# A change to a kernel

A Trainium2 kernel in raw Bass. Each change is traced through the code before it is run; then its result is given, and at the end why.

## The inputs

From the reference program:

~~~python
D_MODEL = 1024
BATCH = 1
SEQ = 512
DEPTH = 1
PLE_DIM = 256
MIX_WIDTH = D_MODEL
ATTN_WIDTH = MIX_WIDTH // 2
CONV_WIDTH = MIX_WIDTH - ATTN_WIDTH
V_DIM = 64
NOPE_DIM = 64
ROPE_DIM = 32
N_ATTN_HEADS = ATTN_WIDTH // V_DIM
Q_RANK = D_MODEL // 4
KV_RANK = D_MODEL // 4
N_CONV_GROUPS = 8
CONV_K = 3
IN_COLS = Q_RANK + KV_RANK + ROPE_DIM + 3 * CONV_WIDTH
D_FF = ((8 * D_MODEL // 3 + 255) // 256) * 256
ROPE_THETA = 10000.0
Q_BLOCK = 128
EPS = 1e-6
DEPTH_2 = 2
CHUNK = 64
N_MIXERS = 2
RET_HEADS = 4
RET_DK = D_MODEL // RET_HEADS
RET_DV = 2 * RET_DK
RET_QK = RET_HEADS * RET_DK
RET_VW = RET_HEADS * RET_DV
ROPE_BASE = 10000.0
ATT_HEADS = 16
ATT_DH = D_MODEL // ATT_HEADS
PAST_CHUNKS = 8
BAND_PAST = PAST_CHUNKS * CHUNK
BAND = (PAST_CHUNKS + 1) * CHUNK
MAX_REL = 256
REL_TABLE = MAX_REL + CHUNK
D_FF_2 = 4 * D_MODEL
_drawn_inputs = setup_inputs
def setup_inputs(seed=0):
    out = dict(first_inputs(seed))
    for name, value in second_inputs(seed + 1).items():
        if name != "x":
            out[name + "_2"] = value
    return out
def setup_inputs(seed=0):
    import zlib
    import numpy as np
    out = dict(_drawn_inputs(seed))
    spreads = {}
    factors = {'ple_norm': 3.065,
     'mix_norm_g_2': 4.024,
     'ret_gn_g_2': 8.0,
     'att_rel_bias_2': 8.0,
     'mlp_norm_g_2': 3.259}
    for name, (base, spread) in spreads.items():
        noise = np.random.default_rng([zlib.crc32(name.encode()), seed]).standard_normal(out[name].shape)
        drawn = base * np.exp(spread * noise) if base else spread * noise
        out[name] = __import__('jax').numpy.asarray(drawn.astype(out[name].dtype))
    for name, factor in factors.items():
        out[name] = (out[name] * factor).astype(out[name].dtype)
    return out
~~~

## The kernel

This version passes the check below. Parts that the changes do not touch are left out, as marked.

~~~python
from contextlib import ExitStack
import concourse.bass as bass
from concourse import mybir
F32 = mybir.dt.float32
F32R = mybir.dt.float32r
I32 = mybir.dt.int32
ALU = mybir.AluOpType
ACT = mybir.ActivationFunctionType
P = 128
S = 512
D = 1024
KD = D // P
CH = 2048
# ... lines 14 to 37 left out
MLP_GROUPS = 4
# ... lines 39 to 48 left out
class Phase:
    def __init__(self, prev, groups, iters=1):
        self.chunks, self.groups, self.iters = len(groups), sum(groups), iters
        self.upto = [sum(groups[:j]) for j in range(len(groups) + 1)]
        self.prev = prev
        if prev is None:
            self.chunk0, self.group0, self.pair0 = 0, 0, (0, 0)
        else:
            self.chunk0 = prev.chunk0 + prev.chunks * prev.iters
            self.group0 = prev.group0 + prev.groups * prev.iters
            self.pair0 = tuple(prev.pair0[p] + prev.pair[p] * prev.iters for p in (0, 1))
        self.odd = self.group0 % 2
        self.pair = tuple((self.groups + (p == self.odd)) // 2 for p in (0, 1))
        assert iters == 1 or self.chunks % 2 == 0
    def chunk(self, j, i=0):
        return Chunk(self, j, i)
    def group(self, pos, i=0):
        return Group(self, pos, i)
class Chunk:
    def __init__(self, ph, j, i):
        self.slot = (ph.chunk0 + j) % 2
        self.number = ph.chunk0 + j + i * ph.chunks
        self.loads = ((ph.chunk0 + j) // 2 + 1) * 16 + i * (ph.chunks // 2 * 16)
        self.early = isinstance(self.number, int) and self.number < 2
        if j >= 2:
            self.two_before = ph.group0 + i * ph.groups + ph.upto[j - 1]
        elif j == 1 and not self.early:
            self.two_before = ph.group0 + i * ph.groups
        elif not self.early:
            p = ph.prev
            self.two_before = ph.group0 - (p.upto[-1] - p.upto[-2])
class Group:
    def __init__(self, ph, pos, i):
        self.pair = (pos + ph.odd) % 2
        self.done = ph.group0 + pos + 1 + i * ph.groups
        self.empty = (ph.pair0[self.pair] + pos // 2) * 2 + i * (2 * ph.pair[self.pair])
        self.virgin = isinstance(self.empty, int) and self.empty == 0
    def bank(self, m):
        return 2 * self.pair + m
    def freed(self, m):
        return self.empty + m + 1
MIX = Phase(None, [1] * 3)
UKV = Phase(MIX, [4])
UQ = Phase(UKV, [4])
CONVS = Phase(UQ, [1] * 5)
WOUT = Phase(CONVS, [1] * 4)
PROJ = Phase(WOUT, [4])
FFN = Phase(PROJ, [1] * 12, 2)
FFN_LAST = Phase(FFN, [1] * 10)
GATE = Phase(FFN_LAST, [1] * 4)
RET = Phase(GATE, [1, 1, 1, 1, 1, 1, 2, 2], RH)
MLP_A = Phase(RET, [1] * 8, MLP_GROUPS)
ATT_ORDER = [(kind, g) for kind, g in zip("qkvqkvqkvqkvoooo", (0, 0, 0, 1, 1, 1, 2, 2, 2, 3, 3, 3, 0, 1, 2, 3))]
ATT = Phase(MLP_A, [4 if kind == "o" else 1 for kind, _ in ATT_ORDER])
ONE_PAIRS = H1 // 2
ONE_QUARTERS = 4 * CONVS.chunks
ONE_EVERY = 5
ATT_PAIRS = H2 // 2
BIAS_AFTER = (6, 8, 9, 11, 12, 14)
ATT_QUARTERS = 4 * (len(ATT_ORDER) - 2)
ATT_FIRST, ATT_EVERY = 3, 6
def pair_at(quarter):
# ... lines 111 to 119 stand in the diff
        self.added = n + 1 if halves else n - 1
        self.index = prev.index + 1 if prev else 0
        self.sq0 = prev.sq0 + prev.n if prev else 0
        self.acc0 = prev.acc0 + prev.added if prev else 0
        self.out0 = prev.out0 + prev.split if prev else 0
N_MIX = Norm(None, 8, 8)
N_Q = Norm(N_MIX, 2, 2)
N_KV = Norm(N_Q, 2, 2)
N_CONVG = Norm(N_KV, 4, 4)
N_ATTG = Norm(N_CONVG, 4, 4)
N_POST = Norm(N_ATTG, 8, 0)
N_FFN = Norm(N_POST, 8, 8)
N_PLE = Norm(N_FFN, 8, 0, halves=True)
N_FPOST = Norm(N_PLE, 8, 0)
N_RET = Norm(N_FPOST, 8, 8, halves=True)
N_MLPA = Norm(N_RET, 8, 8, halves=True)
N_ATT = Norm(N_MLPA, 8, 8, halves=True)
N_MLPB = Norm(N_ATT, 8, 8, halves=True)
N_FINAL = Norm(N_MLPB, 8, 0)
SEMAPHORES = """first_in0 first_in1 first_in2 first_in3 first_hi rows_in pos_in ident_in kr_in ext_in ext_out bias_in0
 bias_in1 bias_in2 bias_in3 decay_in ret_tab_in krep_done out_done raw_ready0 raw_ready1 w_hi_ready w_lo_ready group_done
 pair_free0 pair_free1 memset_done gains_t gains_ready x_t x_copied p_t p_hi p_lo
 norm_sq norm_acc norm_stat norm_ln norm_r col_stat col_ln col_r norm_tmp norm_hi norm_lo
 angle sin_done table kr_hi kr_lo kr_done krope krope_hi krope_lo
 conv_ur conv_tap conv conv_out0 conv_out1 conv_read conv_inv att_weighed w_part kv_hi q_rope qr_hi qr_lo q_nope_hi r_squared ext_built mask_set
 pair_s pair_mx pair_nmx pair_exp pair_rs pair_p pair_t pair_hi pair_lo pair_pv pair_shift pair_o
 post_x o_zero ffn_hi ffn_lo ple_x ple_xhi ple_xlo ple_n ple_e
 ret_part ret_tmp ret_qk_hi ret_qk_lo ret_v ret_v_hi ret_s ret_sd ret_s_hi ret_s_lo ret_pv ret_o
# ... lines 148 to 154 stand in the diff
        def sb(name, shape, dt=F32):
            return ctx.enter_context(nc.sbuf_tensor(name, shape, dt))
        s = {name: ctx.enter_context(nc.semaphore(name)) for name in SEMAPHORES}
        raw_ready = [s["raw_ready0"], s["raw_ready1"]]
        pair_free = [s["pair_free0"], s["pair_free1"]]
        x = sb("x", [P, KD, S])
        o_at = nc.sbuf_base
        o_buf = sb("o_buf", [P, 8, S])
        probs_t = nc.alloc_sbuf_tensor_at("probs_t", (P, 8, S), F32R, offset=o_at)
        hn_hi = sb("hn_hi", [P, KD, S], F32R)
        hn_lo = sb("hn_lo", [P, KD, S], F32R)
        hid_at = nc.sbuf_base
        hid_hi = sb("hid_hi", [P, 16, S], F32R)
        hid_lo = sb("hid_lo", [P, 16, S], F32R)
        e_buf = nc.alloc_sbuf_tensor_at("e_buf", (P, KD, S), F32, offset=hid_at + 8 * S * 4)
        normed_x = nc.alloc_sbuf_tensor_at("normed_x", (P, KD, S), F32, offset=hid_at + 24 * S * 4)
        r_squared_t = nc.alloc_sbuf_tensor_at("r_squared_t", (P, S), F32, offset=hid_at + 27 * S * 4)
        raw = sb("raw", [P, 2, CH])
        w_hi = sb("w_hi", [P, 2, CH], F32R)
        w_lo = sb("w_lo", [P, 2, CH], F32R)
        scr_at = nc.sbuf_base
        scr = sb("scr", [P, 6, S])
        tab = sb("tab", [P, 2, S])
        aux_at = nc.sbuf_base
        aux = sb("aux", [P, 4, S])
        ident = sb("ident", [P, P])
        ones_r = sb("ones_r", [P, P], F32R)
        ones = ones_r[:, :].bitcast(F32)
        sq_halves = nc.alloc_sbuf_tensor_at("sq_halves", (P, 2, S), F32R, offset=scr_at + S * 4)
        aux_halves = nc.alloc_sbuf_tensor_at("aux_halves", (P, 2, S), F32R, offset=aux_at)
        gains = sb("gains", [P, N_GAINS])
        ext_at = nc.sbuf_base
        ext = sb("ext", [H2, EXT])
        att_tmp1 = nc.alloc_sbuf_tensor_at("att_tmp1", (P, S), F32, offset=ext_at)
        freq = sb("freq", [P, 2])
        eps = sb("eps", [P, 1])
        small = sb("small", [P, 5, 8])
        gain_pair = sb("gain_pair", [P, 2])
        rstd = sb("rstd", [P, S])
        ps = ctx.enter_context(nc.psum_tensor("ps", [P, 8, S], F32))
        ssq, sq, tmp, r_bc = scr[:, 0, :], scr[:, 1:3, :], scr[:, 3:5, :], scr[:, 5, :]
        sflat = scr[:, :, :].rearrange("p a b -> p (a b)")
        mx, nmx, sm, rs, r_col = (small[:, n, :] for n in range(5))
        def gain(name, t):
            at = GAIN_AT[name] + t
            return gains[:, at:at + 1]
        block = ctx.enter_context(nc.Block())
        def gain_rows(name):
            lead = " ".join("abc"[:len(T[name].shape) - 1])
            return T[name].rearrange(f"{lead} (t p) -> ({lead} t) p", p=P)
        def ukv_parts():
            slot = UKV.chunk0 % 2
            src = raw[:, slot, :].rearrange("p (k h t c) -> p k t h c", k=2, h=H1, t=2)
            hi_, lo_ = (ap[:, slot, :].rearrange("p (k t h c) -> p k t h c", k=2, t=2, h=H1) for ap in (w_hi, w_lo))
# ... lines 209 to 211 left out
        def uq_parts():
            slot = UQ.chunk0 % 2
            for k in range(2):
                src = raw[:, slot, k * 768:k * 768 + 768].rearrange("p (h c) -> p h c", h=H1)
                def to(start, width):
                    return [ap[:, slot, k * 1024 + start:k * 1024 + start + H1 * width]
                            .rearrange("p (h c) -> p h c", h=H1) for ap in (w_lo, w_hi)]
# ... lines 219 to 351 left out
        def _(sp):
            def load(c, src, k):
                if not c.early:
                    sp.wait_ge(s["w_lo_ready"], c.number - 1)
                cols = src.shape[-1]
                dst = raw[:, c.slot, 0:k * cols].rearrange("p (k c) -> p k c", k=k)
                sp.dma_start(dst, src).then_inc(raw_ready[c.slot], 16)
# ... lines 359 to 361 left out
            first_w = raw[:, 0, :].rearrange("p (k c) -> p k c", k=KD)
            for n in range(4):
                ks, at = slice(2 * n, 2 * n + 2), slice(256 * n, 256 * n + 256)
                sp.dma_start(xt[:, :, at], x_rows[:, :, at]).then_inc(s[f"first_in{n}"], 16)
                sp.dma_start(first_w[:, ks, :], w_in[:, ks, 0:256])\
                    .then_inc(raw_ready[0] if n == 3 else s[f"first_in{n}"], 16)
# ... lines 368 to 440 left out
            load_mlp(MLP_A, 0)
# ... lines 442 to 461 left out
            load_mlp(MLP_B, 1)
            for t in range(4):
                sp.wait_ge(s["fin_left"], t + 1)
                sp.wait_ge(s["fin_right"], t + 1)
# ... lines 466 to 468 left out
        def _(pool):
# ... lines 470 to 478 left out
            pool.wait_ge(raw_ready[1], MIX.chunk(1).loads)
# ... lines 480 to 483 left out
            def lo(number, slot, parts=False, quarters=4):
                pool.wait_ge(s["w_hi_ready"], number + 1)
                for n in range(quarters):
                    at = slice(n * 512, n * 512 + 512)
                    ins = pool.tensor_tensor(w_lo[:, slot, at], raw[:, slot, at], w_hi[:, slot, at].bitcast(F32),
                                             ALU.subtract)
                    if parts and n < 3:
                        ins.then_inc(s["w_part"], 1)
                ins.then_inc(s["w_lo_ready"], 1)
            pool.wait_ge(s["w_lo_ready"], 2)
            lo(MIX.chunk0 + 2, (MIX.chunk0 + 2) % 2)
            pool.wait_ge(s["w_lo_ready"], UQ.chunk0)
            pool.wait_ge(s["w_hi_ready"], UQ.chunk0 + 1)
            for w_lo_part, w_hi_part, raw_part in uq_parts():
                ins = pool.tensor_tensor(w_lo_part, raw_part, w_hi_part.bitcast(F32), ALU.subtract)
            ins.then_inc(s["w_lo_ready"], 1)
            def conv_scaled(half):
                xv = CONV_X[half]
                for m in range(2):
                    pool.wait_ge(pair_free[xv.pair], xv.freed(m))
                    if half == 0 and m == 0:
                        pool.wait_ge(s["r_squared"], 1)
                    u = conv_u[2 * half + m]
                    pool.tensor_tensor(u, u, r_squared, ALU.mult).then_inc(s["conv_ur"], 1)
            for n in range(CONVS.chunks):
                if n == 2:
                    conv_scaled(0)
                lo(CONVS.chunk0 + n, (CONVS.chunk0 + n) % 2)
                if n == 3:
                    conv_scaled(1)
            lo(WOUT.chunk0, WOUT.chunk0 % 2)
            for m in range(2):
                pool.wait_ge(pair_free[CONV_B[0].pair], CONV_B[0].freed(m))
                pool.tensor_tensor(conv_u[m], conv_u[m], rstd[:, :], ALU.mult).then_inc(s["conv_out0"], 1)
            lo(WOUT.chunk0 + 1, (WOUT.chunk0 + 1) % 2)
            lo(WOUT.chunk0 + 2, WOUT.chunk0 % 2, parts=True)
            lo(WOUT.chunk0 + 3, (WOUT.chunk0 + 1) % 2)
            lo(PROJ.chunk0, PROJ.chunk0 % 2)
            for n in range(3):
                lo(FFN.chunk0 + n, (FFN.chunk0 + n) % 2, parts=n == 2)
            first = FFN.chunk0 + 3
            before = (FFN_LAST.chunk0 + 6 - first) // 2
            with pool.Fori(0, before) as i:
                lo(first + 2 * i, first % 2)
                lo(first + 1 + 2 * i, (first + 1) % 2)
            for c in range(first + 2 * before, GATE.chunk0 + 4):
                lo(c, c % 2, parts=c == GATE.chunk0 + 2, quarters=3 if 6 <= c - FFN_LAST.chunk0 < 10 else 4)
            lo(RET.chunk0, RET.chunk0 % 2)
            pool.wait_ge(s["w_lo_ready"], RET.chunk0 + 2)
            def lo_run(first, end):
                after = (end - first) // 2
                with pool.Fori(0, after) as i:
                    lo(first + 2 * i, first % 2)
# ... lines 537 to 561 stand in the diff
                pe.wait_ge(s["w_lo_ready"], c.number + 1)
            def parts_ready(c, earlier):
                def wait(k):
                    if k == 6:
                        chunk_ready(c)
                    elif k % 2 == 0:
                        pe.wait_ge(s["w_part"], earlier + k // 2 + 1)
                return wait
            def three(o, hi, lo, rhs_hi, rhs_lo, start, stop):
                pe.matmul(o, hi, rhs_hi, start=start, stop=False, skip_group_check=True)
                pe.matmul(o, hi, rhs_lo, start=False, stop=False, skip_group_check=True)
                return pe.matmul(o, lo, rhs_hi, start=False, stop=stop, skip_group_check=True)
            def group_empty(g):
                if not g.virgin:
                    pe.wait_ge(pair_free[g.pair], g.empty)
            def product(c, g, kt, cols, m0, act_hi, act_lo, act_wait=None, ks=None, start=True, stop=True):
                hi = w_hi[:, c.slot, 0:kt * cols].rearrange("p (k c) -> p k c", k=kt)
                lo = w_lo[:, c.slot, 0:kt * cols].rearrange("p (k c) -> p k c", k=kt)
                ks = ks or range(kt)
                if start:
                    group_empty(g)
                for k in ks:
                    if act_wait is not None:
                        act_wait(k)
                    for m in range(2):
                        at = slice((m0 + m) * P, (m0 + m) * P + P)
                        ins = three(ps[:, g.bank(m), :], hi[:, k, at], lo[:, k, at],
                                    act_hi[:, k, :], act_lo[:, k, :], start and k == ks[0], stop and k == ks[-1])
                if stop:
                    ins.then_inc(s["group_done"], 1)
                return ins
            def normed(norm):
                return lambda k: pe.wait_ge(s["norm_lo"], norm.out0 + k + 1)
            def stat(norm, total=ssq):
                pe.wait_ge(s["norm_acc"], norm.acc0 + norm.n - 1)
                if norm.index:
                    pe.wait_ge(s["norm_ln"], norm.index)
                pe.matmul(ps[:, 7, :], ones[:, :], total, start=True, stop=True).then_inc(s["norm_stat"], 1)
            def stat_halves(norm, half, halves=sq_halves):
                pe.wait_ge(s["norm_acc"], norm.acc0 + norm.n + half)
                if half == 0:
                    pe.wait_ge(s["norm_ln"], norm.index)
                ins = pe.matmul(ps[:, 7, :], ones_r[:, :], halves[:, half, :],
                                start=half == 0, stop=half == 1, skip_group_check=True)
                if half:
                    ins.then_inc(s["norm_stat"], 1)
            def stat_columns(norm):
                pe.wait_ge(s["norm_acc"], norm.acc0 + norm.n - 1)
                for t in range(4):
# ... lines 611 to 662 left out
            hi = w_hi[:, c.slot, :].rearrange("p (k t c) -> p k t c", k=2, t=2)
            lo = w_lo[:, c.slot, :].rearrange("p (k t c) -> p k t c", k=2, t=2)
            pe.wait_ge(s["norm_lo"], N_KV.out0 + 2)
            for n in range(2):
# ... lines 667 to 673 left out
                ins.then_inc(s["group_done"], 1)
            for n in range(2):
# ... lines 676 to 682 left out
                ins.then_inc(s["group_done"], 1)
            c = UQ.chunk(0)
            chunk_ready(c)
            hi = w_hi[:, c.slot, :].rearrange("p (k c) -> p k c", k=2)
            lo = w_lo[:, c.slot, :].rearrange("p (k c) -> p k c", k=2)
            pe.wait_ge(s["norm_lo"], N_Q.out0 + 2)
            for n, tiles in enumerate(((4, 6), (5, 7), (0, 1), (2, 3))):
# ... lines 690 to 696 left out
                ins.then_inc(s["group_done"], 1)
            def pair_scores(a, tiles):
                p = a.p
                for t in tiles:
                    if t == 1 and tiles is ALL_TILES:
# ... lines 702 to 827 left out
            def ffn_first():
# ... lines 829 to 832 left out
                hi, lo = (ap[:, c.slot, :].rearrange("p (k c) -> p k c", k=KD) for ap in (w_hi, w_lo))
# ... lines 834 to 845 left out
            def ffn(ph, i, g_hid, kt, first=False):
                for j in range(kt // 2):
# ... lines 848 to 850 left out
                    for n in range(2):
# ... lines 852 to 856 left out
                        if ph is FFN and not first and j == 0 and n == 0:
# ... lines 858 to 877 left out
            hi, lo = (ap[:, c.slot, :].rearrange("p (k c) -> p k c", k=KD) for ap in (w_hi, w_lo))
# ... lines 879 to 896 left out
            def values_half(h, half):
                c = RET.chunk(2 + half, h)
                chunk_ready(c)
                hi, lo = (ap[:, c.slot, :].rearrange("p (k c) -> p k c", k=4) for ap in (w_hi, w_lo))
# ... lines 901 to 909 left out
                ins.then_inc(s["group_done"], 1)
# ... lines 911 to 971 left out
            def last_down(c, g):
                hi = w_hi[:, c.slot, :].rearrange("p (k c) -> p k c", k=KD)
                lo = w_lo[:, c.slot, :].rearrange("p (k c) -> p k c", k=KD)
                group_empty(g)
                for m in range(2):
# ... lines 977 to 980 left out
                    ins.then_inc(s["fin_half"] if m == 0 else s["group_done"], 1)
            def mlp(ph, norm, base, to_end=False):
                def body(i, first=False, last=False):
# ... lines 984 to 988 left out
                    for m in range(4):
# ... lines 990 to 992 left out
                        else:
                            product(ph.chunk(4 + m, i), ph.group(4 + m, i), 8, 256, 0, hid_hi, hid_lo,
                                    (lambda k: pe.wait_ge(s["mlp_lo"], base + i * 8 + k + 1)) if m == 0 else None)
# ... lines 996 to 1000 left out
            mlp(MLP_A, N_MLPA, 0)
            def token_quarter(c, g, t):
                hi = w_hi[:, c.slot, :].rearrange("p (k c) -> p k c", k=KD)
                lo = w_lo[:, c.slot, :].rearrange("p (k c) -> p k c", k=KD)
# ... lines 1005 to 1010 left out
                if t == 3:
                    ins.then_inc(s["group_done"], 1)
            def att_quarter(j, n):
# ... lines 1014 to 1019 left out
                elif kind == "o":
# ... lines 1021 to 1023 left out
                    hi, lo = (ap[:, c.slot, :].rearrange("p (k c) -> p k c", k=2) for ap in (w_hi, w_lo))
# ... lines 1025 to 1030 left out
                    ins.then_inc(s["group_done"], 1)
# ... lines 1032 to 1040 left out
            for quarter in range(ATT_QUARTERS):
                p, phase = pair_at(quarter)
                if 0 <= p < ATT_PAIRS:
                    a = PAIRS[p]
                    if phase == 0:
                        if a.half == 0:
                            pe.wait_ge(s["att_in_lo"], a.group * 4 + 4)
# ... lines 1048 to 1050 left out
                            pe.wait_ge(a.sem("mx"), 8 * a.nth + 2)
                        else:
                            pair_scores(a, LATE)
                    if phase == 3:
                        pair_transposes(a, 0)
                    if phase == 4:
                        if a.half == 0:
                            g = ATT.group(ATT.upto[ATT_ORDER.index(("v", a.group))])
                            pe.wait_ge(pair_free[g.pair], g.freed(1))
                        pair_values(a, 0)
                        pair_transposes(a, 1)
                    if phase == 5:
                        pair_values(a, 1)
                att_quarter(2 + quarter // 4, quarter % 4)
            mlp(MLP_B, N_MLPB, MLP_GROUPS * 8, to_end=True)
            def final_transposes(features, tokens):
                for f in features:
                    pe.wait_ge(s["fin_tmp"], f + 1)
                    for t in tokens:
                        ins = pe.transpose(final_ps(t, f), normed_x[:, f, t * P:(t + 1) * P], ident[:, :])
                ins.then_inc(s["fin_t"], 1)
            pe.wait_ge(s["norm_ln"], N_MLPB.index + 1)
            final_transposes(range(4), range(4))
            g = MLP_B.group(7, MLP_GROUPS - 1)
            pe.wait_ge(pair_free[g.pair], g.freed(1))
            g = MLP_B.group(6, MLP_GROUPS - 1)
            pe.wait_ge(pair_free[g.pair], g.freed(1))
            final_transposes((4,), range(4))
            pe.wait_ge(s["norm_acc"], N_FINAL.acc0 + KD - 1)
            for t in range(4):
                ins = pe.matmul(final_stat[:, t:t + 1], ssq[:, t * P:(t + 1) * P], ones[:, 0:1], start=True, stop=True,
                                skip_group_check=True)
            ins.then_inc(s["col_stat"], 1)
            final_transposes((5, 6, 7), range(2))
            final_transposes((5, 6, 7), (2,))
            pe.wait_ge(s["col_ln"], 3)
            final_transposes((5, 6, 7), (3,))
        @block.scalar
        def _(act):
            def split(c, columns=CH):
                act.wait_ge(raw_ready[c.slot], c.loads)
                if not c.early:
                    act.wait_ge(s["group_done"], c.two_before)
                act.activation(w_hi[:, c.slot, 0:columns], raw[:, c.slot, 0:columns], ACT.Copy)\
                    .then_inc(s["w_hi_ready"], 1)
            def split_negated(ph, c):
                act.wait_ge(raw_ready[c.slot], c.loads)
                act.wait_ge(s["group_done"], c.two_before)
                for half in range(2):
# ... lines 1100 to 1106 stand in the diff
                act.activation(dst, ps[:, g.bank(m), :], func).then_inc(pair_free[g.pair], 1)
            def square(norm, t, src, into=sq):
                if t == 0:
                    if norm.index:
                        act.wait_ge(s["norm_stat"], norm.index)
                    act.activation(ssq, src, ACT.Square).then_inc(s["norm_sq"], 1)
                else:
                    used = norm.acc0 + max(0, t - 2)
                    if used:
                        act.wait_ge(s["norm_acc"], used)
                    act.activation(into[:, t % 2, :], src, ACT.Square).then_inc(s["norm_sq"], 1)
            def rsqrt_columns(nth, dim, columns=ps[:, 6, 0:4]):
                act.wait_ge(s["col_stat"], nth + 1)
                act.activation(r_col[:, 0:4], columns, ACT.Ln, scale=1.0 / dim, bias=eps[:, 0:1])\
                    .then_inc(s["col_ln"], 1)
                act.wait_ge(s["col_ln"], nth + 1)
                act.activation(r_col[:, 0:4], r_col[:, 0:4], ACT.Exp, scale=-0.5).then_inc(s["col_r"], 1)
            def rsqrt(norm, dim, r=r_bc):
                act.wait_ge(s["norm_stat"], norm.index + 1)
                act.activation(r, ps[:, 7, :], ACT.Ln, scale=1.0 / dim, bias=eps[:, 0:1])\
                    .then_inc(s["norm_ln"], 1)
                act.wait_ge(s["norm_ln"], norm.index + 1)
                act.activation(r, r, ACT.Exp, scale=-0.5).then_inc(s["norm_r"], 1)
            def hi_tile(norm, t, dst):
                before = N_MIX.split + (N_CONVG.split if norm is N_ATTG else 0)
                act.wait_ge(s["norm_tmp"], norm.out0 - before + t + 1)
                act.activation(dst, tmp[:, t % 2, :], ACT.Copy).then_inc(s["norm_hi"], 1)
            def gained_hi(norm, t, at):
                act.activation(hn_hi[:, t, :], x[:, t, :], ACT.Copy, scale=gain(*at)).then_inc(s["norm_hi"], 1)
            def gained_x(norm, adding, name, row, ph):
                for t in range(KD):
                    g = adding[t // 2]
                    act.wait_ge(pair_free[g.pair], g.freed(t % 2))
                    gained_hi(norm, t, (name, row + t))
                    if t < 2:
                        square(norm, t, x[:, t, :])
                split_negated(ph, ph.chunk(1))
                for t in range(2, KD):
                    square(norm, t, x[:, t, :])
            n0 = GAIN_ROWS[0][1]
            act.dma_start(ident[:, :], T["c_ident"]).then_inc(s["ident_in"], 16)
            act.dma_start(aux[0:n0, 1, 0:P], gain_rows(GAIN_ROWS[0][0])).then_inc(s["ident_in"], 16)
            act.preload_act_table_set("natural_log_exp_and_others")
            act.wait_ge(s["gains_t"], 1)
            act.activation(gains[:, 0:n0], ps[:, 6, 0:n0], ACT.Copy).then_inc(s["gains_ready"], 1)
            act.wait_ge(s["gains_ready"], 1)
            def x_kept(f):
                act.wait_ge(s["norm_lo"], N_MIX.out0 + f + 1)
                act.activation(x[:, f, :], ps[:, 4 + f % 4, :], ACT.Copy).then_inc(s["x_copied"], 1)
# ... lines 1156 to 1158 left out
            def first_high(n):
                if n == 3:
                    act.wait_ge(raw_ready[0], MIX.chunk(0).loads)
# ... lines 1162 to 1164 left out
                act.activation(w_hi[:, 0, at], raw[:, 0, at], ACT.Copy)\
                    .then_inc(s["w_hi_ready" if n == 3 else "first_hi"], 1)
# ... lines 1167 to 1176 left out
            split(MIX.chunk(1))
# ... lines 1178 to 1186 left out
            split(MIX.chunk(2))
# ... lines 1188 to 1203 left out
            def split_parts(c, parts):
                act.wait_ge(raw_ready[c.slot], c.loads)
                act.wait_ge(s["group_done"], c.two_before)
                for _w_lo, w_hi_part, raw_part in parts:
                    ins = act.activation(w_hi_part, raw_part, ACT.Copy)
                ins.then_inc(s["w_hi_ready"], 1)
# ... lines 1210 to 1227 left out
            act.wait_ge(raw_ready[UQ.chunk(0).slot], UQ.chunk(0).loads)
# ... lines 1229 to 1233 left out
            ins.then_inc(s["w_hi_ready"], 1)
# ... lines 1235 to 1243 left out
            split(CONVS.chunk(0))
# ... lines 1245 to 1257 left out
            split(CONVS.chunk(1))
# ... lines 1259 to 1286 left out
            for quarter in range(ONE_QUARTERS + 1):
                p, phase = divmod(quarter - 1, ONE_EVERY)
                a = ONES[p]
                if quarter == ONE_QUARTERS:
                    act.wait_ge(s["conv_read"], 1)
                    conv_hi(0)
                    split(WOUT.chunk(1))
# ... lines 1294 to 1303 left out
                if quarter in (4, 8, 12, 16):
                    n = quarter // 4 + 1
                    split(CONVS.chunk(n) if n < CONVS.chunks else WOUT.chunk(0))
# ... lines 1307 to 1334 left out
            for m, following in enumerate((WOUT.chunk(2), WOUT.chunk(3), PROJ.chunk(0), None)):
                g = WOUT.group(m)
                group_ready(g)
                if following:
                    split(following)
# ... lines 1340 to 1353 left out
            split(FFN.chunk(0))
# ... lines 1355 to 1357 left out
            for n, t in enumerate(FFN_ORDER):
# ... lines 1359 to 1364 left out
                if n == 2:
                    split(FFN.chunk(1))
                    copy_e(3)
            for n, t in enumerate(FFN_ORDER):
                if n == 4:
                    split(FFN.chunk(2))
                if n >= 2:
                    square(N_FFN, n, x[:, t, :])
            split(FFN.chunk(3))
# ... lines 1374 to 1376 left out
            def gate_up(ph, i, g_hid, pairs, first=False):
                for j in range(pairs):
                    gate, up = ph.group(2 * j, i), ph.group(2 * j + 1, i)
                    if ph is FFN and j == 0:
# ... lines 1381 to 1388 left out
                    for m in range(2):
# ... lines 1390 to 1393 left out
                        act.activation(sq[:, m, :], sq[:, m, :], ACT.Silu).then_inc(s["ffn_silu"], 1)
                    columns = 6 * 256 if ph is FFN_LAST and j == pairs - 1 else CH
                    if j or not first:
                        split(ph.chunk(2 * j + 2, i), columns)
                    group_ready(up)
                    if j or not first:
                        split(ph.chunk(2 * j + 3, i), columns)
                    for m in range(2):
                        act.wait_ge(s["ffn_part"], g_hid + 2 * j + m + 1)
                        act.activation(hid_hi[:, 2 * j + m, :], tmp[:, m, :], ACT.Copy).then_inc(s["ffn_hi"], 1)
                    if ph is FFN:
                        for n in range(2):
                            spread_ext(8 * i + 2 * j + n)
            for i in range(2):
                gate_up(FFN, i, i * 8, 4, first=i == 0)
                for m in range(4):
                    split(FFN.chunk(10 + m, i))
# ... lines 1411 to 1415 left out
            for m in range(4):
                g = FFN_LAST.group(6 + m)
                group_ready(g)
                if m < 3:
                    split(FFN_LAST.chunk(8 + m), 6 * 256 if m < 2 else CH)
# ... lines 1421 to 1429 left out
            split(FFN_LAST.chunk(11))
            rsqrt(N_FPOST, D)
            for n, t in enumerate(GATE_ORDER):
# ... lines 1433 to 1436 left out
                if n == GATE_SPLIT + 2:
                    group_ready(GATE.group(0))
                    split(GATE.chunk(2))
# ... lines 1440 to 1444 left out
            split(GATE.chunk(3))
# ... lines 1446 to 1448 left out
            for m in range(1, 4):
                g = GATE.group(m)
                group_ready(g)
                if m == 2:
                    split(RET.chunk(0))
# ... lines 1454 to 1466 left out
            split(RET.chunk(1))
# ... lines 1468 to 1474 left out
            split(RET.chunk(2))
# ... lines 1476 to 1488 left out
            def head(h, first=False):
                if not first:
                    split(RET.chunk(1, h))
                for n in range(2):
# ... lines 1493 to 1496 left out
                    if n or not first:
                        split(RET.chunk(n + 2, h))
# ... lines 1499 to 1504 left out
                split(RET.chunk(4, h))
# ... lines 1506 to 1518 left out
                split(RET.chunk(5, h))
# ... lines 1520 to 1525 left out
                split(RET.chunk(6, h))
# ... lines 1527 to 1537 left out
                split(RET.chunk(7, h))
                act.preload_act_table_set("natural_log_exp_and_others")
                split(RET.chunk(8, h))
# ... lines 1541 to 1543 left out
            def mlp(ph, norm, base, next_norm, next_gain):
                def up(i, first=False):
                    for m in range(4):
# ... lines 1547 to 1551 left out
                        if m:
                            act.wait_ge(s["mlp_lo"], base + i * 8 + 2 * m)
                        for t in range(2):
                            act.wait_ge(pair_free[g.pair], g.freed(t))
                            act.activation(tmp[:, t, :], sq[:, t, :], ACT.Square).then_inc(s["mlp_sq"], 1)
                        for t in range(2):
                            act.wait_ge(s["mlp_sq"], base + i * 8 + 2 * m + t + 1)
                            act.activation(hid_hi[:, 2 * m + t, :], tmp[:, t, :], ACT.Copy)\
                                .then_inc(s["mlp_hi"], 1)
# ... lines 1561 to 1570 left out
                for m in range(4):
# ... lines 1572 to 1577 left out
                    if following and m == 2:
                        split(following)
# ... lines 1580 to 1584 left out
                    if following and m == 3:
                        split(following)
            gained_x(N_MLPA, [RET.group(n, RH - 1) for n in range(6, 10)], "mlp_norm_g_2", 0, MLP_A)
            mlp(MLP_A, N_MLPA, 0, N_ATT, ("mix_norm_g_2", 8))
            def take(j):
                kind, four = ATT_ORDER[j]
                g, slot = ATT.group(ATT.upto[j]), 8 * (four % 2)
                if kind == "v":
                    group_ready(g)
                    for t in range(4):
                        at = slice((t % 2) * 256, (t % 2) * 256 + 256)
                        act.activation(token_parts(four, t)[0], ps[:, g.bank(t // 2), at].rearrange("p (h c) -> p h c", h=4),
                                       ACT.Copy, scale=r_col[:, t:t + 1]).then_inc(s["att_in_hi"], 1)
                elif kind != "o":
                    for m in range(2):
                        act.wait_ge(pair_free[g.pair], g.freed(m))
                        act.activation(hid_hi[:, slot + 2 * "qk".index(kind) + m, :], att_tmp[m], ACT.Copy)\
                            .then_inc(s["att_in_hi"], 1)
# ... lines 1603 to 1605 left out
            split(ATT.chunk(2))
            take(0)
            group_ready(ATT.group(1))
            split(ATT.chunk(3))
            take(1)
            def pair_out_hi(p):
                if p == 5:
                    act.wait_ge(s["group_done"], ATT.group(ATT.upto[ATT_ORDER.index(("v", 3))]).done)
                act.wait_ge(s["pair_o"], 2 * PAIRS[p].nth + 2)
                act.activation(PAIRS[p].out(0), o_sum, ACT.Copy).then_inc(s["two_ohi"], 1)
            def next_split(quarter):
                j = 1 + quarter // 4
                group_ready(ATT.group(ATT.upto[j + 1] - 1))
                split(ATT.chunk(j + 2) if j < 14 else MLP_B.chunk(0))
# ... lines 1620 to 1648 left out
            gained_x(N_MLPB, [ATT.group(ATT.groups - n) for n in (4, 3, 2, 1)], "mlp_norm_g_2", 8, MLP_B)
            mlp(MLP_B, N_MLPB, MLP_GROUPS * 8, N_FINAL, None)
            rsqrt_columns(2, D, final_stat)
            act.wait_ge(s["col_r"], 3)
            act.wait_ge(s["fin_t"], 1)
            for t in range(4):
                act.activation(final_xt[:, t, 0:512], final_ps(t, 0, 4), ACT.Copy, scale=r_col[:, t:t + 1])\
                    .then_inc(s["fin_left"], 1)
        @block.vector
        def _(dve):
            def sums(norm, t, squares=sq):
# ... lines 1660 to 1662 left out
                dve.tensor_tensor(ssq, ssq, squares[:, t % 2, :], ALU.add).then_inc(s["norm_acc"], 1)
                if norm.halves and t == norm.n - 1:
                    dve.wait_ge(s["norm_acc"], norm.acc0 + norm.n - 1)
                    halves = aux_halves if norm is N_PLE else sq_halves
# ... lines 1667 to 1691 left out
            def values_lo(h):
                for t in range(4):
# ... lines 1694 to 1698 left out
                    dve.scalar_tensor_tensor(hid_lo[:, 4 + t, :], o_buf[:, 4 + t, :], nmx[:, t:t + 1],
                                             hid_hi[:, 4 + t, :].bitcast(F32), ALU.add, ALU.subtract)\
# ... lines 1701 to 1703 left out
            def group_ready(g):
                dve.wait_ge(s["group_done"], g.done)
            def add_to(g, m, dst):
                dve.tensor_tensor(dst, ps[:, g.bank(m), :], dst, ALU.add).then_inc(pair_free[g.pair], 1)
            hn, hid = (hn_hi, hn_lo), (hid_hi, hid_lo)
            def first_low(n):
                at = slice(n * 512, n * 512 + 512)
                if n == 3:
                    dve.wait_ge(s["w_hi_ready"], 1)
                else:
                    dve.wait_ge(s["first_hi"], n + 1)
                dve.tensor_tensor(w_lo[:, 0, at], raw[:, 0, at], w_hi[:, 0, at].bitcast(F32), ALU.subtract)\
# ... lines 1716 to 1720 left out
            def angle_less(n, period):
                dve.wait_ge(s["angle"], n)
                dve.scalar_tensor_tensor(angle, turns, -period, angle, ALU.mult, ALU.add).then_inc(s["angle"], 1)
# ... lines 1724 to 1736 left out
            dve.tensor_scalar(turns, angle, INV_TWO_PI, ROUND, ALU.mult, ALU.add).then_inc(s["angle"], 1)
# ... lines 1738 to 1745 left out
            dve.wait_ge(s["w_hi_ready"], 2)
            for n in range(4):
                at = slice(n * 512, n * 512 + 512)
                dve.tensor_tensor(w_lo[:, 1, at], raw[:, 1, at], w_hi[:, 1, at].bitcast(F32), ALU.subtract)\
# ... lines 1750 to 1774 left out
            dve.tensor_scalar(ext[:, 0:255], ext[:, 0:255], ext[:, 255:256], None, ALU.add)\
# ... lines 1776 to 1783 left out
            dve.tensor_scalar(tab[:, 0, :], tab[:, 0, :], -2.0, 1.0, ALU.mult, ALU.add).then_inc(s["table"], 1)
# ... lines 1785 to 1788 left out
            dve.wait_ge(s["w_lo_ready"], UKV.chunk0)
            dve.wait_ge(s["w_hi_ready"], UKV.chunk0 + 1)
# ... lines 1791 to 1799 left out
            dve.tensor_tensor(aux[0:32, 0, :], aux[0:32, 0, :], aux[0:32, 2, :], ALU.add)\
# ... lines 1801 to 1822 left out
            for r in range(2):
# ... lines 1824 to 1830 left out
                dve.tensor_tensor(tmp[:, r, :], tmp[:, r, :], sq[:, r, :], ALU.add).then_inc(s["q_rope"], 1)
# ... lines 1832 to 1845 left out
            def pair_masked(a, tiles, at=MASK_AT):
                for t, b in tiles:
                    dve.wait_ge(a.sem("s"), 8 * a.nth + at[t, b])
                    col = 4 * b + t
                    dve.tensor_tensor_reduce(a.score_sb(b, t), a.score_ps(b, t), a.bias(b, t), a.scale, FMIN, ALU.add,
# ... lines 1851 to 1869 left out
            def pair_sum(a, b):
                here = a.rows(b)
                dve.wait_ge(a.sem("shift"), 2 * a.nth + b + 1)
                dve.tensor_tensor(a.summed(b), a.out_ps(b)[here, :], o_shift[here, :], ALU.add).then_inc(a.sem("o"), 1)
# ... lines 1874 to 1880 left out
            def conv_taps(half):
                for tap in (1, 2):
                    for m in range(2):
# ... lines 1884 to 1888 left out
                        dve.scalar_tensor_tensor(y[:, tap:], u[:, 0:S - tap], w, y[:, tap:], ALU.mult, ALU.add)\
# ... lines 1890 to 1938 left out
            for norm, squares in ((N_CONVG, conv_squares), (N_ATTG, att_squares)):
                for t in range(1, 4):
# ... lines 1941 to 1943 left out
                    dve.tensor_tensor(squares[0], squares[0], squares[t], ALU.add).then_inc(s["norm_acc"], 1)
# ... lines 1945 to 1997 left out
            for n, t in enumerate(FFN_ORDER):
# ... lines 1999 to 2001 left out
                dve.tensor_tensor(x[:, t, :], x[:, t, :], tmp[:, n % 2, :], ALU.add).then_inc(s["post_x"], 1)
# ... lines 2003 to 2012 left out
            for m in range(2):
                dve.wait_ge(s["apart_scaled"], m + 1)
                dve.tensor_tensor(aux[:, 2 + m, :], ps[:, first.bank(m), :], aux[:, 2 + m, :], ALU.add)\
# ... lines 2016 to 2018 left out
            def ffn(ph, i, g_hid, kt, next_norm=None):
                for j in range(kt // 2):
                    gate, up = ph.group(2 * j, i), ph.group(2 * j + 1, i)
                    done = g_hid + 2 * j
                    if ph is FFN and j == 0 and not g_hid:
# ... lines 2024 to 2029 left out
                    else:
                        group_ready(gate)
                        if j:
                            dve.wait_ge(s["ffn_part"], done)
# ... lines 2034 to 2040 left out
                    for m in range(2):
                        dve.wait_ge(s["ffn_silu"], done + m + 1)
                        dve.wait_ge(pair_free[up.pair], up.freed(m))
                        dve.tensor_tensor(tmp[:, m, :], tmp[:, m, :], sq[:, m, :], ALU.mult)\
                            .then_inc(s["ffn_part"], 1)
# ... lines 2046 to 2050 left out
                    if next_norm is None and i == 0 and j == 2:
                        dve.memset(o_buf[:, :, :], 0.0).then_inc(s["o_zero"], 1)
                        dve.wait_ge(s["o_zero"], 1)
                for m in range(4):
# ... lines 2055 to 2070 left out
                    for t in (2 * m, 2 * m + 1):
                        if ph is FFN and i == 0 and t:
                            sums(N_PLE, t, aux[:, 0:2, :])
                        if ph is FFN and i == 1:
# ... lines 2075 to 2086 left out
            for n, t in enumerate(GATE_ORDER):
# ... lines 2088 to 2090 left out
                dve.tensor_tensor(x[:, t, :], x[:, t, :], tmp[:, n % 2, :], ALU.add).then_inc(s["ple_x"], 1)
# ... lines 2092 to 2101 left out
            for m in range(2):
                dve.wait_ge(s["apart_scaled"], 2 + m + 1)
                dve.wait_ge(pair_free[first.pair], first.freed(m))
                dve.tensor_tensor(aux[:, 2 + m, :], aux[:, m, :], aux[:, 2 + m, :], ALU.add).then_inc(s["apart_sum"], 1)
            dve.wait_ge(s["ple_n"], KD)
            def gated(m, t):
# ... lines 2108 to 2117 left out
                dve.tensor_tensor(x[:, k, :], x[:, k, :], tmp[:, t, :], ALU.add).then_inc(s["ple_e"], 1)
# ... lines 2119 to 2136 left out
            dve.wait_ge(s["w_lo_ready"], c.number)
            dve.wait_ge(s["w_hi_ready"], c.number + 1)
            for n in range(4):
                at = slice(n * 512, n * 512 + 512)
                ins = dve.tensor_tensor(w_lo[:, c.slot, at], raw[:, c.slot, at], w_hi[:, c.slot, at].bitcast(F32),
# ... lines 2142 to 2148 left out
            for table in (cos, sin):
                dve.tensor_tensor(table, table, r_bc, ALU.mult).then_inc(s["tab_scaled"], 1)
            dve.wait_ge(s["tab_scaled"], 2)
            dve.wait_ge(s["decay_in"], 16)
            def head(h, last_head=False):
                last = RET.group(1, h)
                dve.wait_ge(pair_free[last.pair], last.empty)
                for n in range(2):
# ... lines 2157 to 2169 left out
                    dve.tensor_tensor(tmp[:, 1, :], tmp[:, 1, :], sq[:, 1, :], ALU.add).then_inc(s["ret_tmp"], 1)
# ... lines 2171 to 2185 left out
                for t in range(1, 4):
# ... lines 2187 to 2189 left out
                    dve.tensor_tensor(ssq, ssq, sq[:, t % 2, :], ALU.add).then_inc(s["ret_acc"], 1)
# ... lines 2191 to 2230 left out
            def final_gained(g, t, f):
                dve.wait_ge(pair_free[g.pair], g.freed(t))
                dve.tensor_scalar(normed_x[:, f, :], x[:, f, :], gain("final_norm_g_2", f), None, ALU.mult)\
                    .then_inc(s["fin_tmp"], 1)
# ... lines 2235 to 2238 left out
            def mlp(ph, norm, base, next_norm, next_gain):
                dve.wait_ge(s["norm_r"], norm.index + 1)
                def body(i):
                    last = isinstance(i, int)
                    for m in range(4):
                        g = ph.group(m, i)
                        group_ready(g)
                        if m:
                            dve.wait_ge(s["mlp_sq"], base + i * 8 + 2 * m)
# ... lines 2248 to 2250 left out
                        for t in range(2):
                            dve.wait_ge(s["mlp_hi"], base + i * 8 + 2 * m + t + 1)
                            dve.tensor_tensor(hid_lo[:, 2 * m + t, :], tmp[:, t, :],
                                              hid_hi[:, 2 * m + t, :].bitcast(F32), ALU.subtract)\
                                .then_inc(s["mlp_lo"], 1)
                    for m in range(4):
                        g = ph.group(4 + m, i)
                        if last and not next_gain and m == 3:
                            dve.wait_ge(s["fin_half"], 1)
# ... lines 2260 to 2279 left out
            mlp(MLP_A, N_MLPA, 0, N_ATT, ("mix_norm_g_2", 8))
            dve.wait_ge(s["norm_r"], N_ATT.index + 1)
            def scale(j):
                kind, four = ATT_ORDER[j]
                if kind in "qk":
# ... lines 2285 to 2287 left out
                    if before:
                        dve.wait_ge(s["att_in_lo"], before)
# ... lines 2290 to 2293 left out
            def take(j):
                kind, four = ATT_ORDER[j]
                slot = 8 * (four % 2)
                if kind == "v":
                    g = ATT.group(ATT.upto[j])
                    for t in range(4):
                        at = slice((t % 2) * 256, (t % 2) * 256 + 256)
                        hi_part, lo_part = token_parts(four, t)
                        dve.wait_ge(s["att_in_hi"], four * 8 + 4 + t // 2 * 2 + 2)
# ... lines 2303 to 2306 left out
                elif kind != "o":
                    at = 2 * "qk".index(kind)
                    for m in range(2):
                        dve.wait_ge(s["att_in_hi"], four * 8 + at + m + 1)
                        dve.tensor_tensor(hid_lo[:, slot + at + m, :], att_tmp[m],
                                          hid_hi[:, slot + at + m, :].bitcast(F32), ALU.subtract)\
                            .then_inc(s["att_in_lo"], 1)
# ... lines 2314 to 2391 left out
            mlp(MLP_B, N_MLPB, MLP_GROUPS * 8, N_FINAL, None)
            dve.wait_ge(s["col_r"], 3)
            for t in range(4):
                dve.wait_ge(s["fin_t"], (3, 3, 4, 5)[t])
                dve.tensor_scalar(final_xt[:, t, 512:1024], final_ps(t, 4, 4), r_col[:, t:t + 1], None, ALU.mult)\
                    .then_inc(s["fin_right"], 1)
# ... lines 2398 to 2438 left out
~~~

## The check

Each version is built for the chip and then run in the instruction-level simulator with its race detector on. The run must end, and the outputs must be finite and agree with the reference within bounds. A version can fail by a data race, a semaphore race, a deadlock, NaN or inf, wrong values, a read of memory that it has not written, or a refusal by the build. The simulator fills memory that was never written with NaN and refuses most reads of bytes that still belong to an earlier tile.

## Change 1, to the kernel above

~~~diff
--- before.py
+++ after.py
@@ -111,9 +111,6 @@
     return divmod(quarter - ATT_FIRST, ATT_EVERY) if quarter >= ATT_FIRST else (-1, -1)
 MLP_B = Phase(ATT, [1] * 8, MLP_GROUPS)
 BY_DMA = MLP_A.chunks * MLP_A.iters - 1
-def dma_index(ph, number):
-    return number - ph.chunk0 - 1 + (BY_DMA if ph is MLP_B else 0)
-N_CHUNKS = MLP_B.chunk0 + MLP_B.chunks * MLP_B.iters
 class Norm:
     def __init__(self, prev, n, split, halves=False):
         self.n, self.split, self.halves = n, split, halves
@@ -148,7 +145,7 @@
  ret_v_mean ret_v_lo ret_sq ret_acc ret_var ret_ln ret_rstd ret_ys ret_gate ret_y ret_y_hi ret_y_lo
  two_ohi two_olo
  gain_pair ffn_old_hi ffn_old_lo apart_done apart_scaled apart_sum gate_old_hi gate_old_lo gate_old_done gate_e_hi gate_e_lo gate_sig gate_read
- neg_ready lo_first_in lo_second_in mlp_sq mlp_hi mlp_lo att_in_hi att_in_lo tab_scaled ffn_silu ffn_part fin_tmp fin_t fin_half fin_left fin_right""".split()
+ neg_ready lo_first_in lo_second_in hi_in mlp_sq mlp_hi mlp_lo att_in_hi att_in_lo tab_scaled ffn_silu ffn_part fin_tmp fin_t fin_half fin_left fin_right""".split()
 def build(nc, T, out):
     ext_rows = nc.dram_tensor("ext_rows", (H2, 64, EXT), F32, kind="Internal").ap()
     with ExitStack() as ctx:
@@ -537,25 +534,31 @@
                     lo(first + 1 + 2 * i, (first + 1) % 2)
                 for c in range(first + 2 * after, end):
                     lo(c, c % 2)
-            def lo_added(n, slot, number):
+            def split_added(ph, n):
+                c = ph.chunk((n + 1) % ph.chunks, (n + 1) // ph.chunks)
+                n += BY_DMA if ph is MLP_B else 0
                 halves = ((slice(0, 1024), s["lo_first_in"]), (slice(1024, 2048), s["lo_second_in"]))
+                pool.wait_ge(raw_ready[c.slot], c.loads)
+                pool.wait_ge(s["group_done"], c.two_before)
+                pool.dma_start(w_hi[:, c.slot, :], raw[:, c.slot, :]).then_inc(s["hi_in"], 16)
                 for half, (at, landed) in enumerate(halves):
                     pool.wait_ge(s["neg_ready"], 2 * n + half + 1)
-                    pool.dma_start(w_lo[:, slot, at], raw[:, slot, at], accum_op=ALU.add).then_inc(landed, 16)
-                pool.wait_ge(s["w_hi_ready"], number + 1)
+                    pool.dma_start(w_lo[:, c.slot, at], raw[:, c.slot, at], accum_op=ALU.add).then_inc(landed, 16)
+                pool.wait_ge(s["hi_in"], 16 * n + 16)
+                pool.nop().then_inc(s["w_hi_ready"], 1)
                 for _at, landed in halves:
                     pool.wait_ge(landed, 16 * n + 16)
                 pool.nop().then_inc(s["w_lo_ready"], 1)
-            def lo_added_run(ph):
+            def split_added_run(ph):
                 first = ph.chunk0 + 1
-                n = dma_index(ph, first)
                 pool.wait_ge(s["w_lo_ready"], first)
-                for m in range(BY_DMA):
-                    lo_added(n + m, (first + m) % 2, first + m)
+                pool.wait_ge(s["w_hi_ready"], first)
+                for n in range(BY_DMA):
+                    split_added(ph, n)
             lo_run(RET.chunk0 + 2, MLP_A.chunk0 + 1)
-            lo_added_run(MLP_A)
+            split_added_run(MLP_A)
             lo_run(ATT.chunk0, MLP_B.chunk0 + 1)
-            lo_added_run(MLP_B)
+            split_added_run(MLP_B)
         @block.tensor
         def _(pe):
             def chunk_ready(c):
@@ -1100,7 +1103,6 @@
                     at = slice(1024 * half, 1024 * half + 1024)
                     act.activation(w_lo[:, c.slot, at], raw[:, c.slot, at], ACT.Copy, scale=-1.0)\
                         .then_inc(s["neg_ready"], 1)
-                act.activation(w_hi[:, c.slot, :], raw[:, c.slot, :], ACT.Copy).then_inc(s["w_hi_ready"], 1)
             def group_ready(g):
                 act.wait_ge(s["group_done"], g.done)
             def copy_out(g, m, dst, func=ACT.Copy):
~~~

### Trace

1. The diff, in order.
- `dma_index` and `N_CHUNKS` are removed.
- Semaphore `hi_in` is added.
- `lo_added` becomes `split_added(ph, n)`. Pool now builds `c = ph.chunk((n + 1) % ph.chunks, (n + 1) // ph.chunks)`, waits on `raw_ready` and `group_done`, and DMAs raw into w_hi. It then does the two accumulating DMAs, waits on `hi_in`, and increments `w_hi_ready` with a nop.
- `lo_added_run` becomes `split_added_run`, with an extra wait on `w_hi_ready`. Both callers are renamed.
- In `split_negated`, ACT loses the w_hi copy and its `w_hi_ready` increment.

2. Removed names. `dma_index(ph, first)` for MLP_A was `first - chunk0 - 1 = 0`, and for MLP_B it was BY_DMA. BY_DMA is 8 * 4 - 1 = 31. The new code adds BY_DMA for MLP_B after choosing c, so n runs 0..30 and then 31..61, as before. No printed line uses N_CHUNKS. The index agrees.

3. The new operand. The hi DMA goes from F32 to F32R and is issued from Pool. The Trainium skill's DMA page says a cast during DMA, a float32r destination included, is allowed on the GpSimd queue only, so the issuing engine is legal. SBUF to SBUF with 128 partitions outermost gives no partition-step problem. Does the cast round as ACT's F32R write does, so that hi plus lo still sums to raw? The Trainium skill does not say. This stays a small open risk for values.

4. `hi_in`. At n = 0 Pool waits for 16, at n = 1 for 32, and at n = 61 for 992. Each wait comes before the next hi DMA, so only one is in flight on this semaphore and 16n + 16 means full landing. `lo_first_in` and `lo_second_in` keep their previous arithmetic. These counts close.

5. `w_hi_ready` has two incrementing engines now. With RH taken as 4 (its line is left out, and `RET_HEADS` is 4), chunk0 runs: UKV 3, UQ 4, CONVS 5, WOUT 10, PROJ 14, FFN 15, FFN_LAST 39, GATE 49, RET 53, MLP_A 85, ATT 117. ACT supplies the first 86, Pool's nops supply chunks 86..116, and ACT resumes at 117. Could ACT's increment for 117 come before Pool's for 116? Possibly, but the next reader is `lo(117)`, which waits for 118. That value needs all of them, and Pool's own nops precede the wait. Inside MLP_A no printed wait uses an intermediate value, since PE uses `w_lo_ready`. The new wait for `first` = 86 precedes Pool's first nop. ACT's split of 118 needs chunk 116 consumed, hence Pool's earlier nop. The suspicion closes.

6. Reuse of raw. SP's load of chunk k+2 waits `w_lo_ready >= k + 1`. Pool's nop for that count follows the waits on `hi_in` and both landed semaphores, and the accumulating DMAs followed ACT's negations. All readers of raw slot k are finished, and this closes.

7. Reuse of w_hi. The overwrite of chunk c's slot must follow PE's last read of chunk c-2. Only `pool.wait_ge(s["group_done"], c.two_before)` can supply that order. The group starts are: UKV 3, UQ 7, CONVS 11, WOUT 16, PROJ 20, FFN 24, FFN_LAST 48, GATE 58, RET 62, MLP_A 62 + 4 * 10 = 102.
- n = 0: j = 1, i = 0, two_before = 102. Chunk 84 ends with group count 102. Correct.
- n = 1: j = 2, two_before = 102 + upto[1] = 103, which is the end of chunk 85. Correct.
- n = 6: j = 7, two_before = 102 + upto[6] = 108, the end of chunk 90. Correct.
- n = 7: `(8 % 8, 8 // 8)` gives j = 0, i = 1, number = 85 + 8 = 93, slot 85 % 2 = 1, loads = 43 * 16 + 64 = 752. These three are correct.
For j = 0 the last branch applies: `self.two_before = ph.group0 - (p.upto[-1] - p.upto[-2])`. It contains no i. RET's last chunk has 2 groups, so the result is 100. Chunk 91 (j = 6) finishes at group count 109. The wait therefore asks for 100 where 109 is required.

8. Does the rest of the code avoid this form? The printed ACT lines cross an iteration by `RET.chunk(8, h)` and `FFN.chunk(10 + m, i)`. There j is at least 2 and upto[j - 1] counts properly: MLP_A.chunk(8, 0) would give 102 + upto[7] = 109. The new modulo turns j = 8, i = 0 into j = 0, i = 1, with the same number and load count but the wrong wait.

9. Could another wait order the hi DMA for 93 after PE's reads of 91?
- `raw_ready[1] >= 752`: the load of 93 waits `w_lo_ready >= 92`, meaning chunk 91's lo is prepared. PE starts 91 on that same condition, so it proves nothing about consumption.
- Pool's previous trip, chunk 92: it waited for `neg_ready` of 92, and ACT gave that after the group of chunk 90 was done (108). That is still one chunk short.
- `neg_ready` for 93 implies 109, but its wait stands after the hi DMA has been issued.
Nothing orders `pool.dma_start(w_hi[:, 1, :], ...)` against the matmuls reading `w_hi[:, 1, ...]` for chunk 91.

10. Does it meet in time? `product` issues 8 * 2 * 3 = 48 matmuls of 512 columns for chunk 91. At the skill's isolated warm gap of about 216 ns this is near 10 us. Once chunk 90 ends, ACT negates 92, and Pool runs two half-slot accumulates and then goes straight to 93's hi DMA. It can land inside chunk 91's reads. PE would then multiply part of 91 by weights of 93. Ordering is absent whatever the exact timing.

11. Other trips. n = 15 and n = 23 repeat the fault for i = 2 and 3, both asking only for 100, and MLP_B repeats it at the same residues. j = 1 with i = 1 gives 102 + 8 = 110, the end of chunk 92, and is right. No deadlock appears: the weak waits are already met, and the correct ones depend on chunks Pool has already released.

12. Weighing. The missing order at n = 7 follows from printed arithmetic and recurs in both MLP phases. The cast's rounding is only an open question and would show at the output. The semaphore counts close. The expected first failure is a data race on w_hi between Pool's DMA and PE's matmul reads, with wrong values as its later consequence.

Verdict before the run: it fails with a data race (chance of passing: 4 in 100).

### Result

The version failed with a data race.

~~~text
RaceCondition: Single-core race (core 0)
WRITE(w_hi) without proper synchronization with prior op READ(w_hi) which is PE instruction #5074, but this WRITE is only synchronized with PE instructions through #5072. The current op is SDMA packets on SWDGE queue 0 (qPoolDynamic) engines 0,1,2,3,4,5,6,7,8,9,10,11,12,13,14,15 (#27 on engine 0).
Prior Instruction I-6167 :  PE Matmult out=[dt.float32@ps_set:[[4096, 128], [1, 512]]] in=[dt.float32r@hid_lo_set:[[8192, 128], [1, 512]], dt.float32r@w_hi_set+2048:[[4096, 128], [1, 128]]] start_tensor_calc=False stop_tensor_calc=False tile_size=(128, 128) tile_position=(0, 0) 
Current Instruction I-856 :  PL DMACopy wait:S[group_done]>=100 out=[dt.float32r@w_hi_set+2048:[[4096, 128], [1, 2048]]] in=[dt.float32@raw_set+2048:[[4096, 128], [1, 2048]]] queue=qPoolDynamic mode=Copy oob_is_err=True cce_op=AluOpType.bypass single_packet=False ant_dge_precooked=False  update:S[hi_in]+=16
~~~

## Trying a fix

Step 7 found this fault. The message's S[group_done]>=100 on the DMA into w_hi slot 1 (+2048) is the trip n = 7. `split_added` builds chunk 93 as j = 0, i = 1 there, while PE #5074 still reads that slot and only #5072 is ordered.

~~~diff
--- before.py
+++ after.py
@@ -536,5 +536,5 @@
                     lo(c, c % 2)
             def split_added(ph, n):
-                c = ph.chunk((n + 1) % ph.chunks, (n + 1) // ph.chunks)
+                c = ph.chunk(n % ph.chunks + 1, n // ph.chunks)
                 n += BY_DMA if ph is MLP_B else 0
                 halves = ((slice(0, 1024), s["lo_first_in"]), (slice(1024, 2048), s["lo_second_in"]))
~~~

Now j runs 1 to 8, so the j = 0 branch is never taken. For n = 7, j = 8, i = 0 keeps number 93, slot 1 and loads 752, and waits for 109; n = 8 waits for 110. MLP_B follows the same form. ACT needs the same counts before its negations, so a new deadlock is unlikely. The remaining risks are the two engines that increment `w_hi_ready`, and the rounding in the DMA to F32R, which would show only as wrong values. Chance of passing: 84 in 100.

The patched version passed the check.

The pass confirms that the corrected counts, 109 in place of 100 for chunk 93 and the matching ones at the other five wraps of the two phases, remove the race and that no other fault stopped the check; the patched version was not run on a chip. The patch cures the fault and gives up no part of the change. "is the trip n = 7" is likely, since n = 15 and n = 23 ask for 100 too. "ACT needs the same counts" guesses at ACT's left-out calls.

## Why change 1 failed

The deciding rule is the code's own `two_before` arithmetic: its last branch holds no `i` and is right only for a phase's first iteration. Before the change, ACT wrote w_hi inside `split_negated`, after its own `group_done` wait. A chip would be exposed too: the Trainium skill's overview page calls unsynced concurrent access to the same memory a real hazard, and PE could multiply by the wrong chunk's weights (not run).

The trace in hindsight. The forecast was right. Steps 7 and 9 decided it, and they hold. Step 5 took RH as 4 from `RET_HEADS`, its own line being left out; 102 and 109 rest on it, and the message's 100, which is 62 + 10 * RH - 2 by the printed phases, bears it out. Step 9's claim that `neg_ready` for 93 implies 109 rests on ACT's left-out call for that chunk. Step 10's timing is an estimate from the skill's isolated gap. The patched version's pass settles, for the simulator and within the check's bounds, the cast and rounding doubt of step 3 and the two-engine `w_hi_ready` count of step 5.

To carry over. When a wait moves to another engine and its chunk object is rebuilt with modulo and division, evaluate the derived wait value at the first wrap between iterations, not only the number, slot and load count.
